# A change to a kernel

A Trainium2 kernel in raw Bass. Each change is traced through the code before it is run; then its result is given, and at the end why.

## The inputs

From the reference program:

~~~python
D_MODEL = 2048
BATCH = 1
SEQ = 256
DEPTH = 1
HEAD_DIM = 128
N_HEADS_DSA = 8
N_HEADS_MOBA = 8
KV_LATENT = 256
IDX_HEADS = 16
IDX_DIM = 64
DSA_TOPK_MAX = 256
MOBA_BLOCK = 256
MOBA_TOPK_MAX = 3
N_MEM = 256
N_HEADS_MEM = 4
D_FF = -(-8 * D_MODEL // (3 * 256)) * 256
ATTN_Q_BLOCK = 128
MOBA_Q_BLOCK = 64
DSA_WIDTH = N_HEADS_DSA * HEAD_DIM
MOBA_WIDTH = N_HEADS_MOBA * HEAD_DIM
MEM_WIDTH = N_HEADS_MEM * HEAD_DIM
SPLIT_SIZES = (DSA_WIDTH, KV_LATENT, IDX_HEADS * IDX_DIM, IDX_DIM, IDX_HEADS,
               MOBA_WIDTH, MOBA_WIDTH, MOBA_WIDTH, D_MODEL, D_MODEL)
IN_WIDTH = sum(SPLIT_SIZES)
ALPHA = (2.0 * DEPTH) ** 0.25
BETA = (8.0 * DEPTH) ** -0.25
LN_EPS = 1e-5
D_MIX = D_MODEL
D_FOURIER = D_MIX // 2
N_FOURIER_GROUPS = 4
FOURIER_GROUP = D_FOURIER // N_FOURIER_GROUPS
D_MLSTM = D_MIX - D_FOURIER
N_MLSTM_HEADS = 4
HEAD_V = D_MLSTM // N_MLSTM_HEADS
HEAD_QK = HEAD_V // 2
D_QK = N_MLSTM_HEADS * HEAD_QK
N_GATES = 4 * N_MLSTM_HEADS
CHUNK = 64
def setup_inputs(seed=0):
    out = dict(first_inputs(seed))
    for name, value in second_inputs(seed + 1).items():
        if name != "x":
            out[name + "_2"] = value
    return out
def setup_inputs(seed=0):
    import zlib
    import numpy as np
    out = dict(_drawn_inputs(seed))
    spreads = {}
    factors = {'b_gate': 8.0,
     'kv_norm_g': 8.0,
     'idx_k_norm_g': 8.0,
     'idx_k_norm_b': 8.0,
     'norm1_w_2': 8.0,
     'mlstm_norm_w_2': 28.144,
     'norm2_w_2': 8.0,
     'b_conv_2': 8.0,
     'norm_f_w_2': 7.681}
    for name, (base, spread) in spreads.items():
        noise = np.random.default_rng([zlib.crc32(name.encode()), seed]).standard_normal(out[name].shape)
        drawn = base * np.exp(spread * noise) if base else spread * noise
        out[name] = __import__('jax').numpy.asarray(drawn.astype(out[name].dtype))
    for name, factor in factors.items():
        out[name] = (out[name] * factor).astype(out[name].dtype)
    return out
~~~

## The kernel

This version passes the check below. Parts that the changes do not touch are left out, as marked.

~~~python
from contextlib import ExitStack
import numpy as np
import concourse.bass as bass
from concourse import mybir
F32 = mybir.dt.float32
F32R = mybir.dt.float32r
BF16 = mybir.dt.bfloat16
I32 = mybir.dt.int32
ALU = mybir.AluOpType
ACT = mybir.ActivationFunctionType
AX_X = mybir.AxisListType.X
P = 128
S = 256
T = S // P
D = 2048
KT = D // P
HD = 128
# ... lines 18 to 24 left out
FT = FF // P
# ... lines 26 to 38 left out
def skew(n, kt):
    return SKEW[n][min(kt, len(SKEW[n]) - 1)] // 4
def block_of(x, n, kt):
    first = S * kt + skew(n, kt)
    return x[:, first:first + S]
# ... lines 44 to 64 left out
SRC, _ = starts(WIDE)
COL, NCOL = starts(COLS)
SIZE = dict(WIDE)
# ... lines 68 to 73 left out
        self.eng, self.sem, self.n, self.i, self.per = eng, sem, 0, None, 0
    def mark(self, ins):
        ins.then_inc(self.sem, 1)
        self.n += 1
    def wait(self):
        self.eng.wait_ge(self.sem, at(self.n, self.i, self.per))
# ... lines 80 to 84 left out
def at(first, i=None, per=0):
    return first if i is None else i * per + first
def two_blocks(nc, x, xt, memt, stream, w_ada, cols, ln_cols, rows, ln_g, ln_b, norm_f, c_row, gate_bias, dft, out, max_store, gate_store):
    with ExitStack() as ctx:
        def sem(name):
            return ctx.enter_context(nc.semaphore(name))
        place = [16512]
        def sb(name, shape, dt=F32, offset=None):
            here = place[0] if offset is None else offset
            if offset is None:
# ... lines 95 to 102 left out
        xhi = sb("xhi", [P, KT * S + 128 // 4], F32R)
# ... lines 104 to 189 left out
        modulated = sb("modulated", [P, 2, 512], F32, at_pool + 16384)
# ... lines 191 to 218 left out
        ps = ctx.enter_context(nc.psum_tensor("ps", [P, 8, 512], F32))
# ... lines 220 to 253 left out
        hi_ready = sem("hi_ready")
        lo_ready = sem("lo_ready")
# ... lines 256 to 271 left out
        xT_done = sem("xT_done")
        xhi_ready = sem("xhi_ready")
        xlo_ready = sem("xlo_ready")
        shi_ready = sem("shi_ready")
        slo_ready = sem("slo_ready")
        var_ready = sem("var_ready")
        rstd_ready = sem("rstd_ready")
        mean_ready = sem("mean_ready")
        sq_ready = sem("sq_ready")
        ln_cols_landed = sem("ln_cols_landed")
        bank_done = sem("bank_done")
        ahead_hi = sem("ahead_hi")
        ahead_lo = sem("ahead_lo")
        added = sem("added")
        gated_ready = sem("gated_ready")
        shift_ready = sem("shift_ready")
        edge_sq = sem("edge_sq")
        edge_var = sem("edge_var")
        edge_root = sem("edge_root")
        normed = [sem(f"normed{t}") for t in range(T)]
        chunk_ready = [sem(f"chunk_ready{t}") for t in range(T)]
        scale_ready = sem("scale_ready")
        offset_ready = sem("offset_ready")
        weighted = sem("weighted")
        first_weighted = sem("first_weighted")
        mem_scaled = sem("mem_scaled")
        mem_rows_ready = sem("mem_rows_ready")
        res_ready = sem("res_ready")
# ... lines 300 to 306 stand in the diff
        ck_squared = sem("ck_squared")
        ck_ready = sem("ck_ready")
        kn_ready = sem("kn_ready")
        small_T = sem("small_T")
        ckhi_ready = sem("ckhi_ready")
        cklo_ready = sem("cklo_ready")
        ki_ready = sem("ki_ready")
        idx_done = sem("idx_done")
        idx_relu = sem("idx_relu")
        idx_added = sem("idx_added")
        qv_ready = sem("qv_ready")
        att_free = sem("att_free")
        att_scores = sem("att_scores")
        att_max = sem("att_max")
        att_exp = sem("att_exp")
        att_p = sem("att_p")
        att_T = sem("att_T")
        att_pT_ready = sem("att_pT_ready")
        att_o = sem("att_o")
        att_ohi = sem("att_ohi")
        sig_ready = sem("sig_ready")
        merged_ready = sem("merged_ready")
        m_scores = sem("m_scores")
        m_max = sem("m_max")
        m_exp = sem("m_exp")
        m_p = sem("m_p")
# ... lines 333 to 372 left out
        dve_order = sem("dve_order")
        def through(g, half=2):
# ... lines 375 to 383 left out
        def _(sp):
# ... lines 385 to 401 left out
            with sp.Fori(0, G // 4 - 1) as i:
                for s in range(4):
                    sp.wait_ge(lo_ready, at(2 * s + 2, i, 8))
                    sp.dma_start(raw[s][:], stream[at(s + 4, i, 4)]).then_inc(raw_landed[s], 16)
            for g in range(G // 4 * 4, G):
                sp.wait_ge(lo_ready, 2 * (g - 4) + 2)
# ... lines 408 to 503 left out
        def _(act):
# ... lines 505 to 508 left out
            def upper(g, i=None, per=0, halves=(0, 1), slot_of=None):
                if g >= G:
                    return
                for half in halves:
                    h = 2 * g + half
                    if g < 3 and half == 0 and i is None:
                        act.wait_ge(first_half_landed[g], 16)
                    elif g < 3 or half == 0:
                        act.wait_ge(raw_landed[g % 4], at(16 * (g // 4 + 1), i, 4 * per))
                    if slot_of is not None:
                        act.wait_ge(weights_used, 2 * slot_of + half + 1)
                    elif h >= 4:
                        act.wait_ge(weights_used, at(h - 3, i, 2 * per))
                    act.activation(whi[:, h % 4], raw[g % 4][:, 1024 * half:1024 * half + 1024], ACT.Copy)\
                       .then_inc(hi_ready, 1)
            def x_first_upper(b):
                if b in xT_landed:
                    act.wait_ge(xT_landed[b], 16)
                act.activation(blocks_of(xhi, 1, b), xT[:, 2 * b:2 * b + 2], ACT.Copy).then_inc(xhi_ready, 1)
            def x_upper(n, b0=0, b1=8, bank=0):
                for b in range(b0, b1):
                    act.wait_ge(xT_done, 8 * (n - 2) + b + 1)
                    act.activation(blocks_of(xhi, n, b), ps[:, bank + b].rearrange("p (k t) -> p k t", k=2), ACT.Copy)\
                       .then_inc(xhi_ready, 1)
            def x_upper_scaled(n, b, scale, shift):
                if b % 2 == 0:
                    act.wait_ge(xT_done, 8 * (n - 2) + b + 1)
                    if b >= 2:
                        act.wait_ge(xlo_ready, 8 * (n - 1) + b - 1)
                    for f in range(2):
                        k = 2 * b + f
                        order.mark(act.activation(modulated[:, 0, S * f:S * f + S], ps[:, 4 + b % 4, S * f:S * f + S], ACT.Identity,
                                                  bias=shift[:, k:k + 1], scale=scale[:, k:k + 1]))
                    order.wait()
                else:
                    act.wait_ge(odd_modulated, 4 * (n - 3) + b // 2 + 1)
                act.activation(blocks_of(xhi, n, b), modulated[:, b % 2].rearrange("p (k t) -> p k t", k=2), ACT.Copy)\
                   .then_inc(xhi_ready, 1)
            def edge_square(e, t, k):
                act.wait_ge(added, 8 * e + 4 * t + k + 1)
                if e < 2 and k == 0:
                    act.wait_ge(shift_ready, 2 * e + t + 1)
                act.activation(ps[:, 4 * t + k], res[:, t, cut(k)], ACT.Square, bias=shift_of(t) if e < 2 else 0.0,
                               accum_out=square_sums(t, k, 1)).then_inc(edge_sq, 1)
            def edge_squares(e, t, k0=0, k1=4):
                for k in range(k0, k1):
                    edge_square(e, t, k)
            def normed_squares(t):
                for k in range(4):
                    act.wait_ge(normed[t], k + 1)
                    act.activation(ps[:, 4 * t + k], res[:, t, cut(k)], ACT.Square, accum_out=square_sums(t, k, 1))\
                       .then_inc(edge_sq, 1)
            def centred_rows():
                act.wait_ge(offset_ready, 1)
                for k in range(4):
                    act.activation(res[:, 0, cut(k)], res[:, 0, cut(k)], ACT.Identity, bias=offset_of(0), scale=scale_of(0))\
                       .then_inc(chunk_ready[0], 1)
            def scaled_rows(count):
                act.wait_ge(scale_ready, count)
                for k in range(4):
                    act.activation(xn[:, 0, cut(k)], res[:, 0, cut(k)], ACT.Copy, scale=scale_of(0)).then_inc(chunk_ready[0], 1)
            def root(t, count):
                act.wait_ge(edge_var, count)
                act.activation(root_of(t), spread(t), ACT.Sqrt, scale=4.0).then_inc(edge_root, 1)
            def second_upper_of_next(g):
# ... lines 574 to 590 stand in the diff
            def upper_of_next(g):
                upper(g, halves=(0,), slot_of=g - 4)
            def second_squares(e, g):
                edge_squares(e, 1, 0, 2)
                upper_of_next(g)
                edge_squares(e, 1, 2, 3)
                second_upper_of_next(g)
                edge_squares(e, 1, 3, 4)
            def first_chunk(n, g, scale, shift):
                first_uppers(n, scale, shift)
                upper(g + 1)
                for b in range(2, 8):
                    x_upper_scaled(n, b, scale, shift)
                    upper(g + (b + 2) // 2, halves=(b % 2,))
            def read_out(c, g, dst, func=ACT.Copy, half=2, i=None, per=0):
                act.wait_ge(weights_used, at(through(g, half), i, 2 * per))
                if i is not None:
                    params_in_place()
                act.activation(dst, pair(c), func).then_inc(pair_read[c % 2], 1)
            def read_out_rows(c, g, dst, func=ACT.Copy, half=2):
                act.wait_ge(weights_used, through(g, half))
                act.activation(dst, ps[:, 2 * (c % 2):2 * (c % 2) + 2, :], func).then_inc(pair_read[c % 2], 1)
            def tiles4(tensor, k0):
                return tensor[:, k0:k0 + 4].rearrange("p k t -> p (k t)")
            g0 = AT["latent"]
            def first_tile_upper(k):
                return act.activation(whi[:, 0, FEW * k:FEW * k + FEW], raw[0][:, FEW * k:FEW * k + FEW], ACT.Copy)
# ... lines 618 to 622 left out
            first_tile_upper(2).then_inc(hi_ready, 1)
# ... lines 624 to 645 left out
            act.activation(ckhi[:].rearrange("p c t -> p (c t)"), ps[:, 4], ACT.Copy).then_inc(ckhi_ready, 1)
            act.wait_ge(small_T, 2)
            act.activation(kiT[:], ps[:, 5, 0:S], ACT.Copy).then_inc(ki_ready, 1)
# ... lines 649 to 656 left out
            for n in range(8):
                g = AT["v_moba"] + n
                upper(g + 1)
                for h in (2 * n, 2 * n + 1):
# ... lines 661 to 663 left out
                    act.activation(idx_r[:, h % 2], ps[:, 4 + h % 4], ACT.Relu, scale=IDX_DIM ** -0.5).then_inc(idx_relu, 1)
# ... lines 665 to 683 left out
            for head in range(HEADS):
                g, q = g0 + 2 * head, head % 4
                for j in range(2):
                    act.activation(qs[:, j], qk[:, 8 * j + head], ACT.Copy).then_inc(qv_ready, 1)
                    act.activation(vs[:, j], vall[:, :, 1024 * j + HD * head:1024 * j + HD * head + HD], ACT.Copy)\
                       .then_inc(qv_ready, 1)
                upper(g + 1)
                for j in range(2):
                    for t, (k0, k1) in enumerate(((0, 128), (128, 384))):
                        act.wait_ge(att_max, 4 * head + 2 * j + t + 1)
                        act.activation(att_e[:, j, k0:k1], att_s[:, j, k0:k1], ACT.Exp, bias=misc(8 + 2 * j + t),
                                       accum_out=misc(12 + 2 * j + t)).then_inc(att_exp, 1)
                upper(g + 2)
                for j in range(2):
                    act.wait_ge(att_T, 2 * head + j + 1)
                    act.activation(att_pT[:, j], ps[:, 6 + j, 0:384], ACT.Copy).then_inc(att_pT_ready, 1)
# ... lines 700 to 703 left out
            def gate(n, src, c, i):
# ... lines 705 to 707 left out
                for m in range(4):
                    ins = act.activation(sig[:, n, S * m:S * m + S], src(m), ACT.Sigmoid,
                                         bias=col[:, bass.ds(at(COL["b_gate"] + KT * n + u + m, i, 8), 1)])
# ... lines 711 to 720 left out
            def wide_start(name, n_ln=None, gamma=gamma, beta=beta):
                act.wait_ge(weights_used, through(AT[name] - 1))
                if n_ln is not None:
# ... lines 724 to 728 left out
            def first_turn(src, hi=shi):
                for s in range(4):
                    act.activation(hi[:, s], src[:, s], ACT.Copy).then_inc(shi_ready, 1)
            def later_turns(name, src, n0, turns, hi=shi):
                g0 = AT[name] + 4 * n0
                def turn(i):
                    for s in range(4):
                        act.activation(hi[:, s], src[:, at(4 * n0 + s, i, 4)], ACT.Copy).then_inc(shi_ready, 1)
# ... lines 737 to 742 left out
            def more_upper(name, s, halves=(0, 1)):
                g = AT[name] + SIZE[name] - 4 + s
                act.wait_ge(raw_landed[g % 4], 16 * (g // 4 + 1))
                for half in halves:
                    act.activation(more_hi[name][:, 2 * (s - 1) + half], raw[g % 4][:, 1024 * half:1024 * half + 1024], ACT.Copy)\
                       .then_inc(hi_ready, 1)
# ... lines 749 to 751 left out
            def last_turn(name, src, n0, hi=shi):
                last = AT[name] + SIZE[name] - 1
                def source(s):
                    act.activation(hi[:, s], src[:, 4 * n0 + s], ACT.Copy).then_inc(shi_ready, 1)
                def half_of_more(s, half):
                    g = last - 3 + s
                    act.wait_ge(raw_landed[g % 4], 16 * (g // 4 + 1))
                    return act.activation(more_hi[name][:, 2 * (s - 1) + half], raw[g % 4][:, 1024 * half:1024 * half + 1024], ACT.Copy)
                def half_of_last(half):
                    act.wait_ge(raw_landed[last % 4], 16 * (last // 4 + 1))
                    act.wait_ge(weights_used, 2 * (last - 4) + half + 1)
                    return act.activation(whi[:, (2 * last + half) % 4], raw[last % 4][:, 1024 * half:1024 * half + 1024], ACT.Copy)
# ... lines 764 to 773 left out
                half_of_more(1, 1).then_inc(hi_ready, 2)
                half_of_more(2, 1).then_inc(hi_ready, 2)
                half_of_last(1).then_inc(hi_ready, 2)
            def squares(src, counts, centred, rows=(0, 1), dst=None):
                for t in rows:
                    act.wait_ge(mean_ready if centred else res_ready, counts[t])
                    bias = misc(2 + t) if centred else 0.0
                    act.activation(ps[:, 4 * t:4 * t + 4].rearrange("p b n -> p (b n)") if dst is None else dst[:], src[:, t],
                                   ACT.Square, bias=bias, accum_out=misc(4 + t)).then_inc(sq_ready, 1)
# ... lines 783 to 790 left out
            def mem_upper(part):
                act.wait_ge(mem_landed, 16 * part + 16)
                for q in range(2):
                    k = 8 * part + 4 * q
                    act.activation(mhi[:, k:k + 4], mem_part[:, 4 * q:4 * q + 4], ACT.Copy).then_inc(mhi_ready, 1)
# ... lines 796 to 823 left out
            for h in range(HEADS_MEM):
                act.wait_ge(m_max, h + 1)
                for t in range(T):
                    act.activation(mem_p[:, h, S * t:S * t + S], ps[:, 4 + h, S * t:S * t + S], ACT.Exp, bias=misc(8 + 2 * h + t),
                                   scale=HD ** -0.5, accum_out=misc(24 + 2 * h + t)).then_inc(m_exp, 1)
# ... lines 829 to 831 left out
            for h in range(HEADS_MEM):
                act.wait_ge(m_T, h + 1)
                act.activation(mem_pT[:, h], ps[:, spare + h % 2], ACT.Copy).then_inc(m_pT, 1)
# ... lines 835 to 840 left out
            for h in range(HEADS_MEM):
                act.wait_ge(m_o, h + 1)
                act.activation(shi[:, h], ps[:, 4 + h, 0:S], ACT.Copy).then_inc(shi_ready, 1)
# ... lines 844 to 897 left out
            for g in range(g0, g0 + 4):
                upper(g + 1)
                if g == g0 + 1:
                    act.wait_ge(g_abs, 1)
                    act.activation(g_e[:], g_e[:], ACT.Exp, scale=-1.0).then_inc(g_exp, 1)
# ... lines 903 to 906 left out
            for n in range(8):
                upper(g0 + n + 1)
                if n % 4 == 3:
# ... lines 910 to 913 left out
                    for t in range(T):
                        ins = act.activation(lv[:, t, 2 * (n // 4):2 * (n // 4) + 2, 0:DV],
                                             ps[:, 2 * (c % 2) + t].rearrange("p (h v) -> p h v", h=2), ACT.Copy)
                    ins.then_inc(pair_read[c % 2], 1)
            act.wait_ge(g_stab, 1)
            act.activation(g_m[:], g_m[:], ACT.Exp, scale=-1.0).then_inc(g_floor, 1)
# ... lines 920 to 925 left out
            for n in range(4):
# ... lines 927 to 935 left out
                act.activation(le[:], lx[:], ACT.Exp, scale=-1.0).then_inc(l_e, 1)
                if n < 2:
                    read_out(c, g0 + 3, tiles4(so, 4 * n), ACT.Sigmoid)
                else:
# ... lines 940 to 942 left out
                    act.activation(uf_late[:], ps[:, 2 * (c % 2) + 1], ACT.Copy).then_inc(uf_copied, 1)
# ... lines 944 to 946 left out
            for h in range(4):
# ... lines 948 to 950 left out
                act.activation(fa_late[:, h % 2], ps[:, bank_of(h), S:2 * S], ACT.Copy).then_inc(f_copied, 1)
                if h == 2:
                    l_squared(LH - 1)
            for h in range(4):
                act.wait_ge(f_second, h + 1)
                act.activation(fy[:, h], ps[:, bank_of(h)], ACT.Copy).then_inc(f_read, 1)
                ends = ps[:, bank_of(h), 0:2 * P + 2].rearrange("p (f k) -> p f k", f=2)[:, :, P // 2:P + 1:P // 2]
                act.activation(mixT[:, 8 + 2 * h:10 + 2 * h, 0:P + 1:P], ends, ACT.Copy).then_inc(f_read, 1)
# ... lines 959 to 973 left out
            def middle_tap(q, i):
# ... lines 975 to 978 left out
                for m in range(4):
                    tap = at(COL["w_conv"] + 2 * FT + FT * q + m, i, 4)
                    bias = at(COL["b_conv"] + FT * q + m, i, 4)
                    ins = act.activation(conv[:, q, S * m:S * m + S], pair(c0 + q)[:, S * m:S * m + S], ACT.Identity,
                                         bias=col[:, bass.ds(bias, 1)], scale=col[:, bass.ds(tap, 1)])
# ... lines 984 to 1014 left out
            def first_row_out(k):
                act.wait_ge(first_weighted, k + 1)
                act.activation(xn[:, 0, cut(k)], xn[:, 0, cut(k)], ACT.Copy, scale=scale_of(0)).then_inc(act_out_ready, 1)
# ... lines 1018 to 1029 left out
            for k in range(2, 4):
                act.activation(xn[:, 1, cut(k)], xn[:, 1, cut(k)], ACT.Copy, scale=scale_of(1)).then_inc(act_out_ready, 1)
        @block.vector
        def _(dve):
            order = Order(dve, dve_order)
            def rest(g, i=None, per=0, halves=(0, 1)):
                if g >= G:
                    return
                for half in halves:
                    h = 2 * g + half
                    dve.wait_ge(hi_ready, at(h + 1, i, 2 * per))
                    dve.tensor_tensor(wlo[:, h % 4], raw[g % 4][:, 1024 * half:1024 * half + 1024], whi[:, h % 4].bitcast(F32),
                                      ALU.subtract).then_inc(lo_ready, 1)
            def x_first_rest(b):
                dve.wait_ge(xhi_ready, b + 1)
                dve.tensor_tensor(blocks_of(xlo, 1, b), xT[:, 2 * b:2 * b + 2], blocks_of(xhi, 1, b).bitcast(F32), ALU.subtract)\
                   .then_inc(xlo_ready, 1)
            def x_rest(n, b0, b1, bank):
                for b in range(b0, b1):
                    dve.wait_ge(xhi_ready, 8 * (n - 1) + b + 1)
                    dve.tensor_tensor(blocks_of(xlo, n, b), ps[:, bank + b].rearrange("p (k t) -> p k t", k=2),
                                      blocks_of(xhi, n, b).bitcast(F32), ALU.subtract)\
                       .then_inc(xlo_ready, 1)
            def x_odd_scaled(n, b, scale, shift):
                dve.wait_ge(xT_done, 8 * (n - 2) + b + 1)
                if b >= 2:
                    dve.wait_ge(xlo_ready, 8 * (n - 1) + b - 1)
                for f in range(2):
                    k = 2 * b + f
                    ins = dve.tensor_scalar(modulated[:, 1, S * f:S * f + S], ps[:, 4 + b % 4, S * f:S * f + S],
                                            scale[:, k:k + 1], shift[:, k:k + 1], ALU.mult, ALU.add)
                ins.then_inc(odd_modulated, 1)
            def x_rest_scaled(n, b):
                dve.wait_ge(xhi_ready, 8 * (n - 1) + b + 1)
# ... lines 1064 to 1079 stand in the diff
                x_rest_scaled(n, 1)
                rest(g + 1, halves=(0,))
                for b in range(2, 8):
                    if b % 2 == 1:
                        x_odd_scaled(n, b, scale, shift)
                    x_rest_scaled(n, b)
                    rest(g + (b + 1) // 2, halves=((b + 1) % 2,))
                rest(g + 4, halves=(1,))
            def modulation(n, i=None, per=0):
                slot = n % 2
                dve.wait_ge(ada_landed[slot], at(16 * (n // 2 + 1), i, 8 * per))
                dve.scalar_tensor_tensor(out=ada[slot][:], in0=ada[slot][:], scalar=1.0, in1=cb[:], op0=ALU.mult, op1=ALU.mult,
                                         accum_out=mod[:, bass.ds(at(n, i, per), 1)]).then_inc(ada_used, 1)
            g0, wide_n = AT["latent"], LATENT + IDX_DIM + IDX_HEADS
            def first_tile_rest(k):
                return dve.tensor_tensor(wlo[:, 0, FEW * k:FEW * k + FEW], raw[0][:, FEW * k:FEW * k + FEW],
                                         whi[:, 0, FEW * k:FEW * k + FEW].bitcast(F32), ALU.subtract)
            x_first_rest(0)
            dve.wait_ge(first_tile_hi, 1)
            first_tile_rest(0).then_inc(first_tile_lo, 1)
            dve.wait_ge(first_tile_hi, 2)
            first_tile_rest(1).then_inc(first_tile_lo, 1)
            x_first_rest(1)
            dve.wait_ge(hi_ready, 1)
            first_tile_rest(2).then_inc(lo_ready, 1)
            rest(g0, halves=(1,))
# ... lines 1106 to 1182 left out
            def best_rounds(n):
                for _ in range(n):
                    order.wait()
                    for t, (work, _, _) in enumerate(seen):
                        order.mark(dve.max(best8[:, t], work))
                    order.wait()
                    for t, (work, _, _) in enumerate(seen):
# ... lines 1190 to 1214 left out
            with dve.Fori(0, 2) as i:
                order.enter(i, 24)
                for q in range(4):
                    g = g0 + 2 * q
                    for j, mask in enumerate((chosen, causal)):
# ... lines 1220 to 1223 left out
                    for j in range(2):
# ... lines 1225 to 1229 left out
                        for t, (k0, k1) in enumerate(((0, 128), (128, 384))):
                            dve.tensor_reduce(misc(8 + 2 * j + t), att_s[:, j, k0:k1], AX_X, ALU.max, negate=True)\
                               .then_inc(att_max, 1)
                    for j in range(2):
# ... lines 1234 to 1236 left out
                        for t, (k0, k1) in enumerate(((0, 128), (128, 384))):
                            dve.tensor_scalar(att_e[:, j, k0:k1], att_e[:, j, k0:k1], misc(12 + 2 * j + t), None, ALU.mult)\
# ... lines 1239 to 1248 left out
            def first_turn(name, src, hi=shi, lo=slo):
                for s in range(4):
                    dve.wait_ge(shi_ready, SRC[name] + s + 1)
                    dve.tensor_tensor(lo[:, s], src[:, s], hi[:, s].bitcast(F32), ALU.subtract).then_inc(slo_ready, 1)
            def rests_of_first_turn(name, ada0=None):
                for s in range(4):
                    rest(AT[name] + s + 1)
                    if ada0 is not None and s in (1, 2):
                        modulation(ada0 + s - 1)
            def later_turns(name, src, n0, turns, ada0=None, hi=shi, lo=slo):
                g0, k0 = AT[name] + 4 * n0, SRC[name] + 4 * n0
                def turn(i):
                    for s in range(4):
                        dve.wait_ge(shi_ready, at(k0 + s + 1, i, 4))
                        dve.tensor_tensor(lo[:, s], src[:, at(4 * n0 + s, i, 4)], hi[:, s].bitcast(F32), ALU.subtract)\
                           .then_inc(slo_ready, 1)
                        rest(g0 + s + 1, i, 4)
                        if ada0 is not None and s in (1, 2):
# ... lines 1267 to 1272 left out
            def more_rest(name, s, halves=(0, 1)):
                g = AT[name] + SIZE[name] - 4 + s
                for half in halves:
                    b = 2 * (s - 1) + half
                    dve.wait_ge(hi_ready, 2 * g + half + 1)
                    dve.tensor_tensor(more_lo[:, b], raw[g % 4][:, 1024 * half:1024 * half + 1024], more_hi[name][:, b].bitcast(F32),
                                      ALU.subtract).then_inc(lo_ready, 1)
            def last_turn(name, src, n0, hi=shi, lo=slo):
                last = AT[name] + SIZE[name] - 1
                turns_before = 3 * ("down1", "out2", "down2").index(name)
                def source(s):
                    dve.wait_ge(shi_ready, SRC[name] + 4 * n0 + s + 1)
                    dve.tensor_tensor(lo[:, s], src[:, 4 * n0 + s], hi[:, s].bitcast(F32), ALU.subtract).then_inc(slo_ready, 1)
# ... lines 1286 to 1303 left out
                dve.wait_ge(hi_ready, through(last - 2))
                half_of_more(1, 1).then_inc(lo_ready, 2)
                dve.wait_ge(hi_ready, through(last - 1))
                half_of_more(2, 1).then_inc(lo_ready, 2)
                dve.wait_ge(hi_ready, through(last))
                half_of_last(1).then_inc(lo_ready, 2)
# ... lines 1310 to 1577 left out
            for d in range(2):
                for n, dst in enumerate((g_in, g_fo)):
                    q = 32 * (2 * d + n)
                    ins = dve.tensor_scalar(dst[:, d], ps[q:q + LH, 2 * (c % 2), 0:S], gbias[q:q + LH, :], None, ALU.add)
# ... lines 1582 to 1736 left out
            def side_taps(q, side, i):
# ... lines 1738 to 1741 left out
                bank = pair(c0 + q)
                to, fro = (1, 0) if side == 0 else (0, 1)
                for m in range(4):
                    tap = at(COL["w_conv"] + 4 * FT * side + FT * q + m, i, 4)
                    ins = dve.scalar_tensor_tensor(
                        out=conv[:, q, S * m + to:S * m + to + S - 1], in0=bank[:, S * m + fro:S * m + fro + S - 1],
# ... lines 1748 to 1798 left out
            for k in range(2):
                dve.tensor_scalar(xn[:, 1, cut(k)], xn[:, 1, cut(k)], scale_of(1), None, ALU.mult).then_inc(out_ready, 1)
            first_row_out(3)
        @block.tensor
        def _(pe):
            def keep_busy(count, bank=0):
                for _ in range(count):
                    pe.matmul(ps[:, bank], warm[:], warm[:, 0:1].to_broadcast([P, 512]), start=True, stop=True, skip_group_check=True)
            def transposed_block(n, src, b):
                for t in range(T):
                    pe.wait_ge(chunk_ready[t], 4 * (n - 3) + b // 2 + 1)
                if b >= 4:
                    pe.wait_ge(xlo_ready, 8 * (n - 1) + b - 3)
                for f in range(2):
                    k = 2 * b + f
                    bank, first = (4 + b % 4, S * f) if b >= 2 else (4 + b + 2 * f, 0)
                    for t in range(T):
                        ins = pe.transpose(ps[:, bank, first + P * t:first + P * t + P], src[:, t, P * k:P * k + P], ident[:])
                    if (b, f) == (0, 0):
                        ins.then_inc(first_T, 1)
                ins.then_inc(xT_done, 1)
            def first_chunk(n, name, src, squared, waiting):
                def blocks_beside(half):
                    if half + 2 < 8:
                        transposed_block(n, src, half + 2)
                pe.wait_ge(edge_sq, squared)
# ... lines 1825 to 1831 stand in the diff
            def blocks_in(hi, lo):
                return (lambda kt: hi[:, kt]), (lambda kt: lo[:, kt])
            def bank_pair(c, i=None, per=0):
                if c >= 2:
# ... lines 1836 to 1847 stand in the diff
                for k in range(ks):
                    kt = k0 + k
                    if h == 0:
                        pe.wait_ge(xlo_ready, k // 2 + 1)
                        if k < 2:
# ... lines 1853 to 1861 stand in the diff
                                o = ps[:, 2 * (c % 2) + m // 2, S * (m % 2):S * (m % 2) + S]
                                ins = pe.matmul(o, w[:, k, P * m:P * m + P], a(kt), start=begins and n == 0 and m % 2 == 0,
                                                stop=ends and n == 2, skip_group_check=True)
                            else:
                                o = ps[:, 2 * (c % 2) + m, 0:width]
                                ins = pe.matmul(o, a(kt)[:, P * m:P * m + P], w[:, k, :], start=begins and n == 0,
                                                stop=ends and n == 2, skip_group_check=True)
                ins.then_inc(weights_used, 1)
            def chunk(g0, c, form, left, tiles=4, k0=0, i=None, per=0, chunks=0, fresh=None, beside=None):
                bank_pair(c, i, chunks)
                for s in range(tiles):
                    for half in range(2):
                        product(g0 + s, half, c, form, left, k0 + 4 * s + 2 * half, 2, 512, s == 0 and half == 0,
                                s == tiles - 1 and half == 1, i, per, fresh)
                        if beside is not None:
                            beside(2 * s + half)
            def wide_tile(g, k, s, i=None, left=(shi, slo), first=False, reads_of=(), rows_first=False):
                hi, lo = left
                steps = [(half, t) for half in range(2) for t in range(T)]
                if s == 3:
                    steps.sort(key=lambda step: step[1])
                if first:
                    steps = [(half, t) for half in range(2) for t in reversed(range(T))]
                if rows_first:
                    steps.sort(key=lambda step: step[1])
                pe.wait_ge(slo_ready, at(k + 1, i, 4))
                for n_step, (half, t) in enumerate(steps):
                    h = 2 * g + half
                    if t == 0 or first:
                        pe.wait_ge(lo_ready, at(h + 1, i, 8))
# ... lines 1892 to 1897 left out
                    for a, w in ((hi, whi), (hi, wlo), (lo, whi)):
                        for n in range(2):
                            ins = pe.matmul(ps[:, 4 * t + 2 * half + n], a[:, s, P * t:P * t + P],
                                            w[:, h % 4, 512 * n:512 * n + 512], start=first and a is hi and w is whi, stop=False,
                                            skip_group_check=True)
                    if n_step == 3 or (s < 3 and not rows_first and n_step == 1):
                        ins.then_inc(weights_used, 1)
                    elif (s == 3 or rows_first) and n_step == 2:
                        ins.then_inc(weights_used, 1)
                    elif s == 3 and n_step == 1:
                        ins.then_inc(first_rows_done, 1)
            def first_two(g, k, left, reads_of):
                hi, lo = left
                steps = [(1, 0, 0), (1, 1, 0), (1, 0, 1), (0, 1, 0), (0, 0, 0), (1, 1, 1), (0, 0, 1), (0, 1, 1)]
                for n_step, (t, half, s) in enumerate(steps):
                    h = 2 * (g + s) + half
                    pe.wait_ge(slo_ready, k + s + 1)
                    pe.wait_ge(lo_ready, h + 1)
# ... lines 1916 to 1919 left out
                    for m, (a, w) in enumerate(((hi, whi), (hi, wlo), (lo, whi))):
                        for n in range(2):
                            ins = pe.matmul(ps[:, 4 * t + 2 * half + n], a[:, s, P * t:P * t + P],
                                            w[:, h % 4, 512 * n:512 * n + 512], start=s == 0 and m == 0, stop=False,
                                            skip_group_check=True)
# ... lines 1925 to 1928 left out
            def last_four(name, g, k, left):
                hi, lo = left
                begins = SIZE[name] == 4
                def sources_and_weights(s, half):
# ... lines 1933 to 1936 left out
                    return (hi, upper), (hi, lower), (lo, upper)
                def step(t, s, n, a, w, m):
                    return pe.matmul(ps[:, 4 * t + n], a[:, s, P * t:P * t + P], w[:, 512 * (n % 2):512 * (n % 2) + 512],
                                     start=begins and s == 0 and m == 0, stop=s == 3 and m == 2, skip_group_check=True)
                def first_rows_by_tiles():
                    for s in range(4):
                        pe.wait_ge(slo_ready, k + s + 1)
                        for half in range(2):
                            pe.wait_ge(lo_ready, 2 * (g + s) + half + 1)
                            passes = sources_and_weights(s, half)
                            if s < 3:
                                for m, (a, w) in enumerate(passes):
                                    for n in (2 * half, 2 * half + 1):
                                        step(0, s, n, a, w, m)
                            else:
                                for n in (2 * half, 2 * half + 1):
                                    for m, (a, w) in enumerate(passes):
                                        ins = step(0, s, n, a, w, m)
                                    ins.then_inc(bank_done, 1)
                def first_rows_by_halves():
                    turns_before = 3 * ("down1", "out2", "down2").index(name)
                    for s in range(4):
                        pe.wait_ge(slo_ready, k + s + 1)
                        if s == 0:
                            pe.wait_ge(lo_ready, 2 * g + 1)
# ... lines 1962 to 1964 left out
                        if s < 3:
                            for m, (a, w) in enumerate(passes):
                                for n in range(2):
                                    step(0, s, n, a, w, m)
                        else:
                            for n in range(2):
                                for m, (a, w) in enumerate(passes):
                                    ins = step(0, s, n, a, w, m)
                                ins.then_inc(bank_done, 1)
                    for n in (2, 3):
                        for s in range(4):
                            if n == 2:
                                pe.wait_ge(lo_ready, through(g + s))
                            for m, (a, w) in enumerate(sources_and_weights(s, 1)):
# ... lines 1979 to 1984 left out
                for n in range(4):
                    for s in range(4):
                        for m, (a, w) in enumerate(sources_and_weights(s, n // 2)):
# ... lines 1988 to 1992 left out
                        elif s == 3:
                            ins.then_inc(bank_done, 1)
            def wide(name, turns, left=(shi, slo), reads_of=(), rows_first=False):
                g0, k0 = AT[name], SRC[name]
                if turns > 1:
                    if name == "down2":
                        first_two(g0, k0, left, reads_of)
                    for s in range(2 if name == "down2" else 0, 4):
                        wide_tile(g0 + s, k0 + s, s, None, left, s == 0, reads_of, s == 0 and rows_first)
                    with pe.Fori(0, turns - 1 if name == "out1" else turns - 2) as i:
                        for s in range(4):
                            wide_tile(g0 + 4 + s, k0 + 4 + s, s, i, left)
                if name != "out1":
                    last_four(name, g0 + 4 * turns - 4, k0 + 4 * turns - 4, left)
            pe.wait_ge(warm_built, 1)
            keep_busy(20, 7)
            g, c = AT["latent"], CH["latent"]
            for n in range(6):
                product(g + n // 2, n % 2, c, "N", tokens(1), 3 * n, min(3, KT - 3 * n), LATENT + IDX_DIM + IDX_HEADS, n == 0,
                        n == 5, fresh=1)
# ... lines 2013 to 2032 left out
            for s in range(8):
# ... lines 2034 to 2038 left out
                for t in range(T):
                    for h in (2 * s, 2 * s + 1):
                        r0 = IDX_DIM * (h % 2)
                        ins = pe.matmul(ps[:, 4 + h % 4, S * t:S * t + S], qi[r0:r0 + IDX_DIM, s, P * t:P * t + P],
                                        kiT[r0:r0 + IDX_DIM, :], start=True, stop=True, skip_group_check=True)
# ... lines 2044 to 2057 left out
            with pe.Fori(0, 2) as i:
                for q in range(4):
# ... lines 2060 to 2062 left out
                    for n in range(4):
                        product(g0 + 2 * q + n // 2, n % 2, c, "T", tokens(1), 8 * (q % 2) + 2 * n, 2, 512, q % 2 == 0 and n == 0,
                                q % 2 == 1 and n == 3, i, 8)
                        if n == 0:
                            pe.wait_ge(qv_ready, at(4 * q + 4, i, 16))
                            pe.wait_ge(att_free, at(2 * q + 1, i, 8))
                            for j, k0 in enumerate((24, 16)):
                                key = qk[:, at(k0 + q, i, 4)]
                                pe.matmul(ps[:, 4 + j, 0:128], qs[:, j, 0:128], key[:, 0:128], start=True, stop=True,
                                          skip_group_check=True)
                                pe.matmul(ps[:, 4 + j, 128:384], qs[:, j, 128:256], key, start=True, stop=True,
                                          skip_group_check=True).then_inc(att_scores, 1)
# ... lines 2075 to 2081 left out
                        if n == 3:
                            for j in range(2):
                                pe.wait_ge(att_pT_ready, at(2 * q + j + 1, i, 8))
                                pe.matmul(ps[:, 4 + j, 0:S], vs[:, j, 0], att_pT[:, j, 0:256], start=True, stop=False,
                                          skip_group_check=True)
                                pe.matmul(ps[:, 4 + j, P:S], vs[:, j, 1], att_pT[:, j, 256:384], start=False, stop=True,
                                          skip_group_check=True).then_inc(att_o, 1)
# ... lines 2089 to 2100 left out
            def queries_beside(half):
                if half in (6, 7):
                    pe.wait_ge(res_ready, 3)
                    for b in range(4 * half - 24, 4 * half - 20):
                        if b >= 4:
                            pe.wait_ge(xlo_ready, 8 + b - 3)
# ... lines 2107 to 2111 left out
                        ins.then_inc(xT_done, 1)
            def scores_beside(half):
                if half == 0:
                    pe.wait_ge(pair_read[CH["q_mem"] % 2], reads(CH["q_mem"]))
                    for h in range(HEADS_MEM):
                        for t in range(T):
                            ins = pe.matmul(ps[:, 4 + h, S * t:S * t + S], qmT[:, h, P * t:P * t + P], kmT[:, h], start=True,
                                            stop=True, skip_group_check=True)
# ... lines 2120 to 2133 left out
            chunk(AT["q_mem"], CH["q_mem"], "T", tokens(2), fresh=2)
# ... lines 2135 to 2137 left out
            for h in range(HEADS_MEM):
                pe.wait_ge(m_pT, h + 1)
                for k in range(2):
                    ins = pe.matmul(ps[:, 4 + h, 0:S], vm[:, k, HD * h:HD * h + HD], mem_pT[:, h, S * k:S * k + S],
                                    start=k == 0, stop=k == 1, skip_group_check=True)
# ... lines 2143 to 2158 left out
            def gate_columns():
                pe.wait_ge(g_floor, 1)
                for n, src in enumerate((g_a, g_m)):
# ... lines 2162 to 2165 left out
                for n, first in enumerate((2 * KT, 5 * KT)):
                    ins = pe.transpose(ps[0:KT, 6, P + P * n:P + P * n + P], mod[:, first:first + KT], ident[:])
                ins.then_inc(g_cols_T, 1)
            def l_products(h):
# ... lines 2170 to 2173 left out
                for st in range(T):
                    ins = pe.matmul(ps[:, 5, S * st:S * st + S], lk[:, h, P * st:P * st + P], lq[:, h], start=True, stop=True,
                                    skip_group_check=True)
                ins.then_inc(l_st, 1)
            def l_values(h):
                pe.wait_ge(l_p, h + 1)
                for d in range(2):
                    for t in range(T):
                        mine = [b for b in BLOCKS if b[0] == d and b[2] <= P * t < b[3]]
                        for n, (_, st, t0, _, c0) in enumerate(mine):
                            q = c0 + P * t - t0
                            ins = pe.matmul(ps[:, 4 + 2 * d + t, 0:DV + 1], lp[:, q:q + P], lv[:, st, h, 0:DV + 1], start=n == 0,
                                            stop=n == len(mine) - 1, skip_group_check=True)
# ... lines 2187 to 2205 left out
            def f_tokens(h):
                c = CH["fourier"] + h // 2
                pe.wait_ge(pair_read[c % 2], reads(c))
                for f in range(2):
                    o = ps[:, bank_of(h), S * f:S * f + S]
                    for part in range(2):
                        left = uf[:, part, S * h + P * f:S * h + P * f + P]
                        if part == 0:
                            ins = pe.matmul(o[:, 64:192], left, dftc[:, 512:640], start=f == 0, stop=f == 1, skip_group_check=True)
                        else:
                            for outer in range(2):
                                ins = pe.matmul(o[:, 192 * outer:192 * outer + 64], left, dftc[:, 640 + 64 * outer:704 + 64 * outer],
                                                start=False, stop=f == 1, skip_group_check=True)
                ins.then_inc(f_first, 1)
            def f_width(h):
                pe.wait_ge(f_halved, h + 1)
                for part, k0, width in ((0, 0, P + 1), (1, P + 1, P - 1)):
                    for fo in range(2):
                        o = 2 * (P + 1) * part + width * fo
                        ins = pe.matmul(ps[:, bank_of(h), o:o + width], dftc[:, 2 * P * part + P * fo:2 * P * part + P * fo + P],
                                        fa[h][:, fo, k0:k0 + width], start=part + fo == 0, stop=part + fo == 2,
                                        skip_group_check=True)
# ... lines 2228 to 2337 left out
~~~

## The check

Each version is built for the chip and then run in the instruction-level simulator with its race detector on. The run must end, and the outputs must be finite and agree with the reference within bounds. A version can fail by a data race, a semaphore race, a deadlock, NaN or inf, wrong values, a read of memory that it has not written, or a refusal by the build. The simulator fills memory that was never written with NaN and refuses most reads of bytes that still belong to an earlier tile.

## Change 1, to the kernel above

~~~diff
--- before.py
+++ after.py
@@ -300,7 +300,6 @@
         mod_ready = sem("mod_ready")
         odd_modulated = sem("odd_modulated")
         first_T = sem("first_T")
-        first_odd = sem("first_odd")
         first_hi = sem("first_hi")
         first_lo = sem("first_lo")
         first_rows_done = sem("first_rows_done")
@@ -574,17 +573,16 @@
                 act.wait_ge(weights_used, 2 * (g - 4) + 5)
                 act.activation(whi[:, (2 * g + 1) % 4], raw[g % 4][:, 1024:2048], ACT.Copy).then_inc(hi_ready, 1)
             def first_uppers(n, scale, shift):
-                def even_scaled(b, bank):
-                    order.mark(act.activation(modulated[:, b, 0:S], ps[:, bank, 0:S], ACT.Identity, bias=shift[:, 2 * b:2 * b + 1],
-                                              scale=scale[:, 2 * b:2 * b + 1]))
-                    order.wait()
+                def scaled(dst, k, bank):
+                    return act.activation(dst, ps[:, bank, 0:S], ACT.Identity, bias=shift[:, k:k + 1], scale=scale[:, k:k + 1])
                 act.wait_ge(first_T, n - 2)
-                even_scaled(0, 4)
-                act.activation(block_of(xhi, n, 0), modulated[:, 0, 0:S], ACT.Copy).then_inc(first_hi, 1)
-                act.wait_ge(first_odd, n - 2)
-                act.activation(block_of(xhi, n, 1), modulated[:, 0, S:2 * S], ACT.Copy).then_inc(xhi_ready, 1)
+                scaled(block_of(xhi, n, 0), 0, 4).then_inc(first_hi, 1)
+                act.wait_ge(xT_done, 8 * (n - 2) + 1)
+                scaled(block_of(xhi, n, 1), 1, 6).then_inc(xhi_ready, 1)
                 act.wait_ge(xT_done, 8 * (n - 2) + 2)
-                even_scaled(1, 5)
+                order.mark(scaled(modulated[:, 1, 0:S], 2, 5))
+                scaled(modulated[:, 1, S:2 * S], 3, 7).then_inc(odd_modulated, 1)
+                order.wait()
                 act.wait_ge(odd_modulated, 4 * (n - 3) + 1)
                 act.activation(blocks_of(xhi, n, 1), modulated[:, 1].rearrange("p (k t) -> p k t", k=2), ACT.Copy)\
                    .then_inc(xhi_ready, 1)
@@ -1064,16 +1062,16 @@
                 dve.tensor_tensor(blocks_of(xlo, n, b), modulated[:, b % 2].rearrange("p (k t) -> p k t", k=2),
                                   blocks_of(xhi, n, b).bitcast(F32), ALU.subtract).then_inc(xlo_ready, 1)
             def first_chunk(n, g, scale, shift):
-                def odd_scaled(b, bank):
-                    dve.wait_ge(xT_done, 8 * (n - 2) + b + 1)
-                    return dve.tensor_scalar(modulated[:, b, S:2 * S], ps[:, bank, 0:S], scale[:, 2 * b + 1:2 * b + 2],
-                                             shift[:, 2 * b + 1:2 * b + 2], ALU.mult, ALU.add)
-                odd_scaled(0, 6).then_inc(first_odd, 1)
+                def scaled(k, bank):
+                    order.mark(dve.tensor_scalar(modulated[:, 0, S * k:S * k + S], ps[:, bank, 0:S], scale[:, k:k + 1],
+                                                 shift[:, k:k + 1], ALU.mult, ALU.add))
+                    order.wait()
                 dve.wait_ge(first_hi, n - 2)
+                scaled(0, 4)
                 dve.tensor_tensor(block_of(xlo, n, 0), modulated[:, 0, 0:S], block_of(xhi, n, 0).bitcast(F32), ALU.subtract)\
                    .then_inc(first_lo, 1)
-                odd_scaled(1, 7).then_inc(odd_modulated, 1)
                 dve.wait_ge(xhi_ready, 8 * (n - 1) + 1)
+                scaled(1, 6)
                 dve.tensor_tensor(block_of(xlo, n, 1), modulated[:, 0, S:2 * S], block_of(xhi, n, 1).bitcast(F32), ALU.subtract)\
                    .then_inc(xlo_ready, 1)
                 rest(g, halves=(1,))
@@ -1825,7 +1823,7 @@
                 keep_busy(waiting)
                 transposed_block(n, src, 0)
                 transposed_block(n, src, 1)
-                keep_busy(2)
+                keep_busy(1)
                 chunk(AT[name], CH[name], "T", tokens(n), fresh=n, beside=blocks_beside)
             def tokens(n):
                 return (lambda kt: block_of(xhi, n, kt)), (lambda kt: block_of(xlo, n, kt))
@@ -1836,12 +1834,10 @@
                     pe.wait_ge(pair_read[c % 2], at(c // 2, i, per))
             def product(g, half, c, form, left, k0, ks, width, first, last, i=None, per=0, fresh=None):
                 h = 2 * g + half
-                by_single = fresh is not None and fresh >= 3 and k0 == 0
-                if by_single:
-                    pe.wait_ge(first_lo, fresh - 2)
-                elif fresh is not None and h > 0:
+                by_pass = fresh is not None and fresh >= 3 and k0 <= 2
+                if fresh is not None and h > 0 and not by_pass:
                     pe.wait_ge(xlo_ready, 8 * (fresh - 1) + (k0 + ks + 1) // 2)
-                if h > 0:
+                if h > 0 and not by_pass:
                     pe.wait_ge(lo_ready, at(h + 1, i, 2 * per))
                 hi, lo = (w[:, h % 4, 0:ks * width].rearrange("p (k n) -> p k n", k=ks) for w in (whi, wlo))
                 lhi, llo = left
@@ -1853,9 +1849,27 @@
                             pe.wait_ge(first_tile_lo, k + 1)
                         else:
                             pe.wait_ge(lo_ready, 1)
-                    if by_single and k == 1:
-                        pe.wait_ge(xlo_ready, 8 * (fresh - 1) + 1)
                     begins, ends = first and k == 0, last and k == ks - 1
+                    if by_pass:
+                        for n, (w, a) in enumerate(((hi, lhi), (lo, lhi), (hi, llo))):
+                            if n == 0:
+                                pe.wait_ge(hi_ready, h + 1)
+                                if kt == 0:
+                                    pe.wait_ge(first_hi, fresh - 2)
+                                else:
+                                    pe.wait_ge(xhi_ready, 8 * (fresh - 1) + kt // 2 + 1)
+                            if n == 1:
+                                pe.wait_ge(lo_ready, h + 1)
+                            if n == 2:
+                                if kt == 0:
+                                    pe.wait_ge(first_lo, fresh - 2)
+                                else:
+                                    pe.wait_ge(xlo_ready, 8 * (fresh - 1) + kt // 2 + 1)
+                            for m in range(4):
+                                o = ps[:, 2 * (c % 2) + m // 2, S * (m % 2):S * (m % 2) + S]
+                                ins = pe.matmul(o, w[:, k, P * m:P * m + P], a(kt), start=begins and n == 0 and m % 2 == 0,
+                                                stop=ends and n == 2, skip_group_check=True)
+                        continue
                     for m in range(width // P if form == "T" else T):
                         for n, (w, a) in enumerate(((hi, lhi), (hi, llo), (lo, lhi))):
                             if form == "T":
~~~

### Trace

1. The hunks, in order.
 - Semaphores: `first_odd` is removed.
 - ACT `first_uppers`: blocks 0 and 1 of `xhi` are written straight from banks 4 and 6. `modulated[:, 1]` is now written wholly by ACT from banks 5 and 7, and ACT increments `odd_modulated`.
 - DVE `first_chunk`: both halves of `modulated[:, 0]` are now written by DVE from banks 4 and 6, with `order.mark`/`order.wait`.
 - PE `first_chunk`: `keep_busy(2)` becomes `keep_busy(1)`.
 - PE `product`: `by_single` becomes `by_pass` for `k0 <= 2`, moving the waits.
 - PE inner loop: a pass-major loop over `hi*hi`, `lo*hi`, `hi*lo`, with new waits on `hi_ready`, `first_hi` and `xhi_ready`.

2. `first_odd`. Its printed increment (DVE) and its printed wait (ACT) both go. The wait's replacement is `act.wait_ge(xT_done, 8 * (n - 2) + 1)`, which covers the new source, bank 6. No printed use remains.

3. ACT block 0 and block 1. PE puts block 0 as f=0 to bank 4 and f=1 to bank 6 (`4 + b + 2 * f`), and block 1 to banks 5 and 7. `first_T` is incremented on the last transpose of (0, 0), so bank 4 is written when ACT reads it. `xT_done` for n=3 reaches 9 after bank 6 and 10 after banks 5 and 7; ACT waits 9 before bank 6 and 10 before 5 and 7. The operands are legal: ScalarE may read PSUM, and the bias and scale are `[P, 1]` columns, the form `x_upper_scaled` uses. Could an older reader of `xhi` still be running? `first_T` comes from PE after all its earlier matmuls, and the Trainium skill's tensor-engine page says matmuls complete in program order. That closes the overwrite against PE's own reads.

4. Value of block 0. `xhi` is ACT's rounded scale-and-shift, while DVE recomputes the value with `ALU.mult, ALU.add` and subtracts `xhi`. The sum hi+lo equals the DVE value up to the low part's own rounding, whatever last-bit difference ACT's fused form makes. That difference is absorbed into `xlo`, so accuracy is kept.

5. DVE reads of PSUM. `dve.wait_ge(first_hi, n - 2)` precedes `scaled(0, 4)`. ACT raises `first_hi` on the activation that read bank 4, itself after `first_T`, so PE's write and ACT's read both precede. Bank 6: `wait_ge(xhi_ready, 8 * (n - 1) + 1)` precedes `scaled(1, 6)`; for n=3 that is 17, raised by the activation reading bank 6. Can ACT and DVE read one bank together? While DVE reads 4, ACT may read 6, 5 or 7; while DVE reads 6, ACT may read 5 or 7. PE then writes only banks 0-3 until block 2. No collision.

6. DVE read after write. `scaled` marks and waits on `dve_order` before the `tensor_tensor` reads `modulated[:, 0]`. The wait is needed, since the vector page says a DRAIN does not protect a same-engine read, and it is there. The count is kept by `order.n`. How `order` leaves its loop mode is in left-out lines, so the count there cannot be checked. The second scaled write goes to `S:2*S`, apart from the bytes the first subtract reads.

7. `modulated[:, 0]` reuse. ACT next writes it at b=2 after `xlo_ready` 8*(n-1)+1, which DVE raises on the subtract of block 1, behind the subtract of block 0 on the strict-FIFO queue. At the start, DVE's write follows `first_hi`, hence ACT's earlier work and PE's through `first_T`.

8. `modulated[:, 1]`. Is ACT's new write to `S:2*S` ordered after DVE's last read in the previous chunk? For n=4 that read is `x_rest_scaled(3, 7)`, which raises `xlo_ready` to 24. PE waited for 24 in chunk 3 (k0=14: `8*2 + 17//2` = 24) before the transposes that raise `xT_done` to 18, on which ACT waits. Later, DVE rewrites it at b=3 behind `xlo_ready` 8*(n-1)+2, hence after ACT's copy and DVE's own subtract. ACT's copy waits `order.wait()` for `0:S` and `odd_modulated` for `S:2*S`, so both halves are ready.

9. `odd_modulated` now has increments from two engines. Could a DVE increment satisfy ACT's wait for 4*(n-3)+1? For n=3, ACT raises 1. DVE's b=3 increment comes after `x_rest_scaled(n, 1)`, which waits `xhi_ready` 18, raised after ACT passed its wait for 1. Then b=3, 5, 7 give 2, 3, 4. For n=4, ACT raises 5 after its own wait for 4 at b=7 of the previous chunk. Every increment is ordered with every wait; no semaphore race.

10. PE waits, `by_pass`. First trip, n=3, half 0, k0=0, ks=2.
 - kt=0: pass 0 waits `hi_ready` h+1 and `first_hi` 1; pass 1 waits `lo_ready` h+1; pass 2 waits `first_lo` 1.
 - kt=1: `xhi_ready` 17, then `xlo_ready` 17.
 - Half 1 (k0=2): kt=2 and kt=3 wait `xhi_ready` 18 and `xlo_ready` 18.
 - Half 2 (k0=4) takes the old path: `xlo_ready` 16 + 7//2 = 19.
 Each operand has its wait: `whi` through `hi_ready`, `wlo` through `lo_ready`. Is `hi_ready` h+1 the right count? DVE's `rest` uses the same `h+1` for the same half, all printed increments are ACT's, and the `then_inc(hi_ready, 2)` of the wide stage are followed by DVE waits `through(last)`, so the totals agree.

11. Accumulation. For k=0, pass 0: m=0 starts bank 2*(c%2), m=1 follows without start, m=2 starts the next bank, m=3 follows. The PSUM page says `first_mm` clears the whole bank's bits and later writes to clear bits overwrite. m=1's columns are therefore overwritten once, and passes 1 and 2 add to all four. No start recurs within a bank after data is in it, since it needs `first`, n == 0 and k == 0. `stop` is false for these halves. `ins.then_inc(weights_used, 1)` follows the loop, with `ins` the last matmul, so the weight slot is released after every pass. The loop fixes four m; the printed `fresh >= 3` caller passes "T" and width 512.

12. Bank reuse beside the chunk. Block 2 is transposed into bank 6 after half 0, with no wait of its own because b < 4. Half 0 ended behind `xlo_ready` 17, raised after `scaled(1, 6)` was waited on, and after ACT's read. Block 3 goes to bank 7 after half 1, behind `xlo_ready` 18, after ACT's copy that waited for the bank 7 read. Block 4 to bank 4 and block 5 to bank 5 wait for 17 and 18 and are covered as well.

13. Deadlock? ACT needs only the transposes of blocks 0 and 1, which PE issues before `chunk`. DVE needs `first_hi` and `xhi_ready` 17, both raised without a PE product of this chunk. `rest(g, halves=(1,))` comes after DVE's block 1, and PE's half 0 needs only half 0's `lo_ready`. PE's kt=0 waits are all raised without a PE product of this chunk. No cycle appears. `keep_busy(1)` writes only bank 0 as before and only shortens the filler.

14. Nothing failing is found. The riskiest new access is PE's write of block 2 into bank 6, now read by both ACT and DVE; the `xlo_ready` wait of pass 2 at kt=1 closes it. Next is the shared `odd_modulated`, closed by `x_rest_scaled`'s `xhi_ready` wait. The remaining doubt lies in `order`'s state on DVE in left-out lines. The forecast is a pass.

Verdict before the run: it passes the check (chance of passing: 86 in 100).

### Result

The version passed the check. It also gave the right result on a Trainium2 chip.

## Why change 1 passed

A near version failed with a data race:

~~~text
PsumBankConflict: PSUM bank conflict (core 0): Activation READ(ps) and the earlier DVE READ(ps) both use PSUM bank 4, partitions 0-31, and nothing orders them: the earlier instruction is DVE instruction #620 and engine Activation is only synchronized with DVE instructions through #616.
[cut]
~~~

From that version to this one:

~~~diff
--- before.py
+++ after.py
@@ -1067,12 +1067,10 @@
                                                  shift[:, k:k + 1], ALU.mult, ALU.add))
                     order.wait()
-                dve.wait_ge(first_T, n - 2)
+                dve.wait_ge(first_hi, n - 2)
                 scaled(0, 4)
-                dve.wait_ge(first_hi, n - 2)
                 dve.tensor_tensor(block_of(xlo, n, 0), modulated[:, 0, 0:S], block_of(xhi, n, 0).bitcast(F32), ALU.subtract)\
                    .then_inc(first_lo, 1)
-                dve.wait_ge(xT_done, 8 * (n - 2) + 1)
+                dve.wait_ge(xhi_ready, 8 * (n - 1) + 1)
                 scaled(1, 6)
-                dve.wait_ge(xhi_ready, 8 * (n - 1) + 1)
                 dve.tensor_tensor(block_of(xlo, n, 1), modulated[:, 0, S:2 * S], block_of(xhi, n, 1).bitcast(F32), ALU.subtract)\
                    .then_inc(xlo_ready, 1)
~~~

The place that could most easily break is the shared read of banks 4 and 6. After the change ACT reads bank 4 for `block_of(xhi, n, 0)` and bank 6 for `block_of(xhi, n, 1)`, and DVE reads the same banks in `scaled(0, 4)` and `scaled(1, 6)`. The PSUM skill page states the rule: two different engines may not use one bank and quadrant at the same time, reads against reads included.

In the passing version `dve.wait_ge(first_hi, n - 2)` stands before `scaled(0, 4)`. `first_hi` is raised by the ACT instruction that reads bank 4, so DVE reads after it. For bank 6, `dve.wait_ge(xhi_ready, 8 * (n - 1) + 1)` does the same; for n=3 it waits for 17.

The near version let DVE start `scaled(0, 4)` on `first_T` and `scaled(1, 6)` on `xT_done`. Those order DVE after PE only, while ACT waited for the same PE events. The message names an ACT read and a DVE read of bank 4 with nothing ordering them, which fits `scaled(0, 4)`; the instruction ids are not printed in the code, so the exact pair is likely. Bank 6 had the same gap in the code; no printed message names it. The two waits moved up in the single differing hunk close both.

The trace in hindsight. The forecast was right. Step 5 decided it: it puts `first_hi` before `scaled(0, 4)` and 17 before `scaled(1, 6)`.

Step 14 ranks PE's write of block 2 into bank 6 as riskiest; the near run points instead at the ACT and DVE reads of bank 4, which step 5 had closed.

Step 10 is right about the printed `hi_ready` increments, but it states more than they prove in "so the totals agree": lines of the wide stage are left out, so that count was partly inferred.

Step 12 is false in "with no wait of its own because b < 4": `transposed_block` waits on `chunk_ready[t]` for every block, and only the `xlo_ready` wait is skipped for b < 4. Its conclusion stands, since the `xlo_ready` wait in half 0 orders the write to bank 6.

Step 6 left `order`'s count open as resting on left-out lines; the pass settles it for the simulator and the chip run gave the right result.

To carry over. When a change makes a second engine read a PSUM bank another engine already reads, check that one read waits on the other's completion, not merely on the matmul or transpose that filled the bank.
